# A change to a kernel

A Trainium2 kernel in Tile. Each change is traced through the code before it is run; then its result is given, and at the end why.

## The inputs

From the reference program:

~~~python
D_MODEL = 1024
BATCH = 1
SEQ = 512
DEPTH = 1
DEC_BATCH = 1
DEC_SEQ = 64
PAST_LEN = 256
CHUNK = 64
Q_BLOCK = 128
EPS = 1e-6
SSD_HEADS = 8
SSD_HEAD_DIM = 64
SSD_WIDTH = SSD_HEADS * SSD_HEAD_DIM
SSD_GROUPS = 2
D_STATE = 128
CONV_W = 4
CONV_DIM = SSD_WIDTH + 2 * SSD_GROUPS * D_STATE
MLA_HEADS = 8
QK_NOPE = 64
QK_ROPE = 32
V_HEAD = 64
Q_LORA = 256
KV_LORA = 128
MLA_WIDTH = MLA_HEADS * V_HEAD
ROPE_BASE = 10000.0
MIX_WIDTH = SSD_WIDTH + MLA_WIDTH
S_Z = SSD_WIDTH
S_XBC = S_Z + CONV_DIM
S_DT = S_XBC + SSD_HEADS
S_Q = S_DT + Q_LORA
IN_PROJ = S_Q + KV_LORA + QK_ROPE
D_FF = -(-(8 * D_MODEL) // (3 * 256)) * 256
kernel_name = "hybrid_ssd_mla_streaming_step"
~~~

The reference program's inputs, by name, type and shape:

~~~text
x_prompt: float32 [1, 512, 1024]
x_sample: float32 [1, 64, 1024]
cache_mla_ckv: float32 [1, 1, 256, 128]
cache_mla_krope: float32 [1, 1, 256, 32]
state_ssm: float32 [1, 1, 8, 64, 128]
state_conv: float32 [1, 1, 3, 1024]
w_in: float32 [1, 1024, 1960]
w_uq: float32 [1, 256, 768]
w_uk: float32 [1, 128, 8, 64]
w_uv: float32 [1, 128, 8, 64]
w_out: float32 [1, 1024, 1024]
norm_mix: float32 [1, 1024]
q_norm: float32 [1, 256]
kv_norm: float32 [1, 128]
ssd_norm: float32 [1, 512]
conv_w: float32 [1, 4, 1024]
conv_b: float32 [1, 1024]
dt_bias: float32 [1, 8]
a_log: float32 [1, 8]
d_skip: float32 [1, 8]
norm_ffn: float32 [1, 1024]
w_gate: float32 [1, 1024, 2816]
w_up: float32 [1, 1024, 2816]
w_down: float32 [1, 2816, 1024]
norm_final: float32 [1024]
~~~

## The kernel

This version passes the check below.

~~~python
from contextlib import ExitStack
import numpy as np
import concourse.bacc as bacc
import concourse.bass as bass
import concourse.tile as tile
from concourse import mybir
from concourse.bass_utils import run_bass_kernel_spmd
from concourse._compat import with_exitstack
F32 = mybir.dt.float32
F32R = mybir.dt.float32r
AF = mybir.ActivationFunctionType
ALU = mybir.AluOpType
AX = mybir.AxisListType.X
PSUM = bass.MemoryType.PSUM
DRAM = bass.MemoryType.DRAM
P = 128
D = 1024
KT = D // P
TP, TS = 512, 64
T = TP + TS
TH = T // 2
PAST = 256
NKEY = T + PAST
H = 8
LQ, LKV = 256, 128
NOPE, ROPE, HD = 64, 32, 64
DFF = 2816
FT = DFF // P
FH = FT // 2
EPS = 1e-6
SCALE = (NOPE + ROPE) ** -0.5
UPW = 3 + TP + 3 + TS
LAST = 18
C_NM, C_NF, C_NL, C_QN, C_KN, C_SN = 0, 8, 16, 24, 26, 27
C_CW, C_CB, C_DS, C_DB, C_AL, C_N = 31, 63, 71, 75, 83, 91
WT_XBC, WT_Z = 0, 8
SM_M = 48
@with_exitstack
def hybrid_layer_kernel(ctx: ExitStack, tc: tile.TileContext, a, o):
    nc = tc.nc
    pe, act, dve, pool, sp = nc.tensor, nc.scalar, nc.vector, nc.gpsimd, nc.sync
    def open_pool(name, **kw):
        p = tc.tile_pool(name=name, reuse_waits="tile", **kw)
        return p, p.__enter__()
    def close(p):
        p.__exit__(None, None, None)
    cst = ctx.enter_context(tc.tile_pool(name="cst", bufs=1))
    tpool = ctx.enter_context(tc.tile_pool(name="tpool", bufs=7))
    wpool = ctx.enter_context(tc.tile_pool(name="wpool", bufs=7))
    midp = ctx.enter_context(tc.tile_pool(name="midp", bufs=1))
    cpool = ctx.enter_context(tc.tile_pool(name="cpool", bufs=5))
    a_, apool = open_pool("apool", bufs=4)
    dpool = ctx.enter_context(tc.tile_pool(name="dpool", bufs=1, space=DRAM))
    psA_, psA = open_pool("psA", bufs=2, space=PSUM)
    def slot(pl, tag, name, **kw):
        return pl.tile([P, 2, T], F32, tag=tag, name=name, **kw)
    def tmp(name, w=T):
        return tpool.tile([P, UPW], F32, tag="t", name=name)[:, :w]
    def halves(ap):
        return ap.rearrange("p (a b) -> p a b", a=2)
    par = cst.tile([P, C_N], F32, name="par")
    act.dma_start(par, a["par"])
    act.preload_act_table_set("natural_log_exp_and_others")
    ident = cst.tile([P, P], F32, name="ident")
    upper = cst.tile([P, P], F32, name="upper")
    ones = cst.tile([P, P], F32, name="ones")
    pool.memset(ones, 1.0)
    epsb = cst.tile([P, 1], F32, name="epsb")
    pool.memset(epsb, EPS)
    nepsb = cst.tile([P, 1], F32, name="nepsb")
    pool.memset(nepsb, -0.5 * EPS)
    def col(c):
        return par[:, c : c + 1]
    wout = [wpool]
    def wslot(wp, name, dt=F32):
        return wp.tile([P, 1024], dt, tag="w", name=name)
    def split_weights(raw, name, wp=None):
        n = raw.shape[1]
        hi, lo = (wslot(wp or wout[0], f"{z}_{name}", F32R)[:, :n] for z in ("wh", "wl"))
        act.copy(hi, raw)
        dve.tensor_tensor(lo, raw, hi.bitcast(F32), ALU.subtract)
        return hi, lo
    def weights(src, n, name):
        raw = wslot(wpool, f"wr_{name}")
        sp.dma_start(raw[:, :n], src)
        return split_weights(raw[:, :n], name)
    def product(ps, terms, n, start=True, stop=True, m=P):
        last = len(terms) - 1
        for k, ((whi, wlo), (xhi, xlo)) in enumerate(terms):
            for i, (w, x) in enumerate(((whi, xhi), (whi, xlo), (wlo, xhi))):
                for hf in range(2):
                    pe.matmul(
                        ps[:m, hf, :n], w, x[:, hf * n : (hf + 1) * n],
                        start=start and k == 0 and i == 0, stop=stop and k == last and i == 2,
                    )
    def wk(w, k, m=P):
        return tuple(z[:, k * m : (k + 1) * m] for z in w)
    def hilo(s):
        r = s.bitcast(F32R)
        return r[:, 0], r[:, 1]
    def split_scaled(s, src, g):
        act.activation(s.bitcast(F32R)[:, 0], src, AF.Copy if g is None else AF.Identity, scale=1.0 if g is None else g)
        if g is None:
            dve.tensor_tensor(s.bitcast(F32R)[:, 1], src, s[:, 0], ALU.subtract)
        else:
            dve.scalar_tensor_tensor(s.bitcast(F32R)[:, 1], src, g, s[:, 0], ALU.mult, ALU.subtract)
    def sum_squares(ssq, src, first):
        if first:
            act.activation(ssq, src, AF.Square)
        else:
            q = tmp("sq", src.shape[1])
            act.activation(q, src, AF.Square)
            dve.tensor_tensor(ssq, ssq, q, ALU.add)
    def mm_tile(name):
        return psA.tile([P, 2, 512], F32, tag="mm", name=name)
    def channel_sums(ssq, ps):
        for hf in range(2):
            pe.matmul(ps[:, hf, :TH], ones, ssq[:, hf * TH : (hf + 1) * TH], start=True, stop=True)
        return ps
    def norm_steps(R, src, n, view=lambda z: z, eps=True):
        w = R.shape[1] if len(R.shape) == 2 else T
        y0, nv, u = (view(tmp(f"nr_{z}", w)) for z in "yvu")
        def first():
            act.activation(y0, src, AF.Ln, scale=1.0 / n, bias=epsb if eps else 0.0)
            dve.tensor_scalar(nv, src, -0.5 / n, -0.5 * EPS if eps else 0.0, ALU.mult, ALU.add)
            act.activation(y0, y0, AF.Exp, scale=-0.5)
            act.activation(u, y0, AF.Square)
        def second():
            dve.tensor_tensor(u, u, nv, ALU.mult)
            dve.scalar_tensor_tensor(R, u, 1.5, y0, ALU.add, ALU.mult)
        return first, second, nv
    def norm_half(R, src, n, view=lambda z: z):
        first, second, nv = norm_steps(R, src, n, view)
        first()
        second()
        return nv
    def norm_factor(R, ps, n):
        norm_half(halves(R), ps[:, :, :TH], n, halves)
    NF = 3
    psS_, psS = open_pool("psS", bufs=1, space=PSUM)
    st_, st = open_pool("st", bufs=3, side="right")
    xs = []
    ssq = tmp("ssq_x")
    R1 = cst.tile([P, T], F32, name="R1")
    R1h = halves(R1)
    pss = [psS.tile([P, 2, 512], F32, name=f"ps_first{i}") for i in range(2)] + [mm_tile("ps_first2")]
    warm = mm_tile("ps_warm")
    for i in range(8):
        pe.matmul(warm[:, 0, :P], ones, ones, start=True, stop=True)
    xsd, bc, sz = (midp.tile([P, 4, T], F32, tag=z, name=z) for z in ("xsd", "bc", "sz"))
    xrs = []
    for k in range(KT):
        xr = (xsd, bc)[k // 4][:, k % 4]
        xrs.append(xr)
        sp.dma_start(xr, a["xT"][:, k])
        wr = st.tile([P, NF * P], F32, tag="raw", name=f"wr_first{k}", bufs=KT)
        wh = st.tile([P, NF * P], F32R, tag="hi", name=f"wh_first{k}")
        wl = st.tile([P, NF * P], F32R, tag="lo", name=f"wl_first{k}")
        sp.dma_start(wr, a["w_first"][:, k])
        s = slot(apool, "a1" if k < 4 else "a2", f"xs{k}")
        xs.append(hilo(s))
        split_scaled(s, xr, col(C_NM + k))
        (dve.tensor_copy if k == 0 else act.copy)(wh, wr)
        dve.tensor_tensor(wl, wr, wh.bitcast(F32), ALU.subtract)
        sum_squares(ssq, xr, k == 0)
        if k == KT - 1:
            with tc.high_priority(60):
                norm_factor(R1, channel_sums(ssq, mm_tile("ps_norm")), D)
        for i in range(NF):
            product(pss[i], [(wk((wh, wl), i), xs[k])], TH, start=k == 0, stop=k == KT - 1)
    close(st_)
    ck_, ckp = open_pool("ckp", bufs=1, side="right")
    ckv = ckp.tile([P, 2, NKEY], F32R, name="ckv")
    krall = ckp.tile([ROPE, NKEY], F32, name="krall")
    Rq = ckp.tile([P, T], F32, name="Rq")
    Rqh = halves(Rq)
    qk_, qkp = open_pool("qkp", bufs=2, side="right")
    rot_, rotp = open_pool("rotp", bufs=1, side="right")
    ckf = slot(cpool, "c", "ckf").rearrange("p a b -> p (a b)")[:, :NKEY]
    ssy = R1
    sp.dma_start(ident, a["ident"])
    sp.dma_start(ckf[:, T:], a["cache_ckvT"])
    ckr = tmp("ckr")
    dve.tensor_tensor(halves(ckr), pss[0][:, :, :TH], R1h, ALU.mult)
    cq = slot(cpool, "c", "cq")
    cs = slot(cpool, "c", "cos_sin")
    sp.dma_start(cs, a["cos_sin"])
    ssq2, ssk = tmp("ssq2"), tmp("ssk")
    for k in range(2):
        dve.tensor_tensor(halves(cq[:, k]), pss[1 + k][:, :, :TH], R1h, ALU.mult)
    close(psS_)
    psB_, psb = open_pool("psB", bufs=2, space=PSUM)
    def small_ps(tag, name):
        return psb.tile([P, 512], F32, tag=tag, name=name)
    def norm_ps():
        return psb.tile([P, 2, 512], F32, tag="nm", name="ps_norm", bufs=1)
    def in_tile(t, m=P):
        w = weights(a["w_in"][t][:, : KT * m], KT * m, f"in{t}")
        ps = mm_tile(f"ps_in{t}")
        product(ps, [(wk(w, k, m), xs[k]) for k in range(KT)], TH, m=m)
        return ps[:m, :, :TH]
    k1, k2, kr1, kr2, kt, rr0, rr1, qt0, qt1 = (
        rotp.tile([P, T], F32, name=z) for z in ("k1", "k2", "kr1", "kr2", "kt", "rr0", "rr1", "qt0", "qt1")
    )
    wsm = rotp.tile([P, KT, SM_M], F32, name="w_small")
    sp.dma_start(wsm, a["w_small"])
    dve.tensor_tensor(wsm, wsm, par[:, C_NM : C_NM + KT].unsqueeze(2).to_broadcast([P, KT, SM_M]), ALU.mult)
    pss_ = mm_tile("ps_small")[:, 0, :TH]
    for k in range(KT):
        for hf in range(2):
            pe.matmul(
                pss_[64 * hf : 64 * hf + SM_M], wsm[:, k], xrs[k][:, hf * TH : (hf + 1) * TH],
                start=k == 0, stop=k == KT - 1,
            )
    for hf in range(2):
        cols = slice(hf * TH, (hf + 1) * TH)
        for z, r0, n in ((k1, 0, 24), (k2, 32, 16)):
            r = slice(64 * hf + r0, 64 * hf + r0 + n)
            dve.tensor_tensor(z[0:n, cols], pss_[r], R1[r, cols], ALU.mult)
    sum_squares(ssk, ckr, True)
    for k in range(2):
        sum_squares(ssq2, cq[:, k], k == 0)
    Rk = tmp("Rk")
    norm_factor(Rk, channel_sums(ssk, norm_ps()), LKV)
    norm_factor(Rq, channel_sums(ssq2, norm_ps()), LQ)
    dve.tensor_scalar(Rq, Rq, SCALE, None, ALU.mult)
    dve.scalar_tensor_tensor(ckf[:, :T], ckr, col(C_KN), Rk, ALU.mult, ALU.mult)
    pool.dma_start(o["ckvT"], ckf[:, :T])
    act.copy(ckv[:, 0], ckf)
    dve.tensor_tensor(ckv[:, 1], ckf, ckv.bitcast(F32)[:, 0], ALU.subtract)
    cqn = []
    for k in range(2):
        s = slot(cpool, "c", f"cqn{k}")
        split_scaled(s, cq[:, k], col(C_QN + k))
        cqn.append(hilo(s))
    sp.dma_start(upper, a["upper"])
    NCH = 5
    NC8 = NCH * H
    g1 = lambda name, w=NC8: cst.tile([P, w], F32, name=name)
    ch = lambda z: z.rearrange("p (c h) -> p c h", h=H)
    dt, e, s1, qq, acc = g1("dt"), g1("sp_e"), g1("sp_s"), g1("sp_q"), g1("sp_a")
    ea, dA, cum, ncum = g1("ea", H), g1("dA"), g1("cum"), g1("ncum")
    cumT = cst.tile([NC8, P], F32, name="cumT")
    cumD = dpool.tile([NC8, P], F32, name="cumD")
    def step_sizes():
        pdt = small_ps("sc", "ps_dt")
        for c in range(NCH):
            n = P if c < 4 else TS
            pe.transpose(pdt[:n, c * 24 : c * 24 + 24], k1[0:24, c * P : c * P + n], ident[:24, :24])
        pool.memset(dt, 0.0)
        dv = pdt[:, : 24 * NCH].rearrange("p (c h) -> p c h", h=24)[:, :, 16:24]
        dve.tensor_copy(ch(dt)[:, :4], dv[:, :4])
        dve.tensor_copy(ch(dt)[:TS, 4], dv[:TS, 4])
        dve.tensor_tensor(ch(dt), ch(dt), par[:, C_DB : C_DB + H].unsqueeze(1).to_broadcast([P, NCH, H]), ALU.add)
        act.activation(e, dt, AF.Abs)
        act.activation(e, e, AF.Exp, scale=-1.0)
        dve.tensor_scalar(s1, e, 2.0, None, ALU.add)
        dve.reciprocal(s1, s1)
        dve.tensor_tensor(s1, s1, e, ALU.mult)
        dve.tensor_tensor(qq, s1, s1, ALU.mult)
        dve.tensor_scalar(acc, qq, 1.0 / 15, None, ALU.mult)
        for d in (13, 11, 9, 7, 5, 3):
            dve.scalar_tensor_tensor(acc, acc, 1.0 / d, qq, ALU.add, ALU.mult)
        dve.scalar_tensor_tensor(acc, acc, 1.0, s1, ALU.add, ALU.mult)
        dve.tensor_scalar(dt, dt, 0.0, None, ALU.max)
        dve.scalar_tensor_tensor(dt, acc, 2.0, dt, ALU.mult, ALU.add)
        pool.memset(dt[TS:, 4 * H :], 0.0)
        act.activation(ea, par[:, C_AL : C_AL + H], AF.Exp)
        dve.scalar_tensor_tensor(ch(dA), ch(dt), -1.0, ea.unsqueeze(1).to_broadcast([P, NCH, H]), ALU.mult, ALU.mult)
    def step_sums():
        pcum = small_ps("sc", "ps_cum")
        pe.matmul(pcum[:, :NC8], upper, dA, start=True, stop=True)
        dve.tensor_copy(cum, pcum[:, :NC8])
        dve.tensor_scalar(ncum, pcum[:, :NC8], -1.0, None, ALU.mult)
    def step_rows():
        pct = small_ps("sc", "ps_cumT")
        pe.transpose(pct[:NC8, :P], cum, ident)
        dve.tensor_copy(cumT, pct[:NC8, :P])
        pool.dma_start(cumD, cumT)
    hcw = cst.tile([P, 40], F32, name="hcw")
    dve.tensor_scalar(hcw, par[:, C_CW : C_CW + 40], 0.5, None, ALU.mult)
    hist = cst.tile([P, 8, 3], F32, name="hist")
    sp.dma_start(hist, a["state_convT"])
    nconv = cst.tile([P, 8, 6], F32, name="nconv")
    def conv_tile(t):
        ps = in_tile(WT_XBC + t)
        up = tmp(f"up{t}", UPW)
        pool.memset(up[:, 0:3], 0.0)
        act.copy(up[:, 3 + TP : 6 + TP], hist[:, t])
        dve.tensor_tensor(up[:, 3 : 3 + TH], ps[:, 0], R1[:, :TH], ALU.mult)
        dve.tensor_tensor(up[:, 3 + TH : 3 + TP], ps[:, 1, : TP - TH], R1[:, TH:TP], ALU.mult)
        dve.tensor_tensor(up[:, 6 + TP :], ps[:, 1, TP - TH :], R1[:, TP:], ALU.mult)
        pool.tensor_copy(nconv[:, t, 0:3], up[:, TP : TP + 3])
        pool.tensor_copy(nconv[:, t, 3:6], up[:, UPW - 3 :])
        n = UPW - 3
        acc = tmp(f"cacc{t}", n)
        act.activation(acc, up[:, 0:n], AF.Identity, scale=hcw[:, 4 * t : 4 * t + 1], bias=hcw[:, 32 + t : 33 + t])
        for j in range(1, 4):
            dve.scalar_tensor_tensor(acc, up[:, j : j + n], hcw[:, 4 * t + j : 4 * t + j + 1], acc, ALU.mult, ALU.add)
        th = tmp(f"cth{t}", n)
        act.activation(th, acc, AF.Tanh)
        dst = (xsd, bc)[t // 4][:, t % 4]
        dve.scalar_tensor_tensor(dst[:, :TP], th[:, :TP], 1.0, acc[:, :TP], ALU.add, ALU.mult)
        dve.scalar_tensor_tensor(dst[:, TP:], th[:, TP + 3 :], 1.0, acc[:, TP + 3 :], ALU.add, ALU.mult)
    def k_rope():
        kr = (kr1, kr2)
        c16, s16 = cs[0:16, 0], cs[0:16, 1]
        for i, (f, g, op) in enumerate(((c16, s16, ALU.subtract), (s16, c16, ALU.add))):
            dve.tensor_tensor(kr[i][0:16], k1[0:16], f, ALU.mult)
            dve.tensor_tensor(kt[0:16], k2[0:16], g, ALU.mult)
            dve.tensor_tensor(kr[i][0:16], kr[i][0:16], kt[0:16], op)
            pool.dma_start(krall[i * 16 : i * 16 + 16, :T], kr[i][0:16])
        pool.dma_start(krall[:, T:], a["cache_kropeT"])
        pool.dma_start(o["kropeT"], krall[:, :T])
    rrp = []
    def q_rope():
        w = weights(a["w_uqr"], 512, "uqr")
        rr = (rr0, rr1)
        for i in range(2):
            ps = mm_tile(f"ps_qr{i}")
            product(ps, [(wk(w, 2 * i + k), cqn[k]) for k in range(2)], TH)
            dve.tensor_tensor(halves(rr[i]), ps[:, :, :TH], Rqh, ALU.mult)
        s = slot(cpool, "c", "rrp")
        u = qt0
        dve.tensor_tensor(s[:, 0], rr[0], cs[:, 0], ALU.mult)
        dve.tensor_tensor(u, rr[1], cs[:, 1], ALU.mult)
        dve.tensor_tensor(s[:, 0], s[:, 0], u, ALU.subtract)
        u = qt1
        dve.tensor_tensor(s[:, 1], rr[0], cs[:, 1], ALU.mult)
        dve.tensor_tensor(u, rr[1], cs[:, 0], ALU.mult)
        dve.tensor_tensor(s[:, 1], s[:, 1], u, ALU.add)
        rrp.append(s)
    for i, t in enumerate((4, 5, 6, 7, 0, 1, 2, 3)):
        conv_tile(t)
        if i == 1:
            step_sizes()
        if i == 3:
            step_sums()
        if i == 2:
            k_rope()
        if i == 4:
            step_rows()
        if i == 6:
            q_rope()
    close(rot_)
    close(psB_)
    close(psA_)
    psQ_, psq = open_pool("psQ", bufs=3, space=PSUM)
    psH_, psh = open_pool("psH", bufs=2, space=PSUM)
    def bank(tag, name):
        return (psq if tag == "sc" else psh).tile([P, 512], F32, tag=tag, name=name, bufs={"sc": 3, "pp": 3, "hm": 2}[tag])
    def product_halves(terms, n, name, evac):
        for hf in range(2):
            ps = bank("hm", f"{name}_{hf}")
            cols = slice(hf * n, (hf + 1) * n)
            for k, ((whi, wlo), (xhi, xlo)) in enumerate(terms):
                for i, (w, x) in enumerate(((whi, xhi), (whi, xlo), (wlo, xhi))):
                    pe.matmul(
                        ps[:, :n], w, x[:, cols], start=k == 0 and i == 0, stop=k == len(terms) - 1 and i == 2,
                    )
            evac(ps[:, :n], cols)
    def z_tile(t):
        w = weights(a["w_in"][WT_Z + t], 1024, f"z{t}")
        zh, th = tmp(f"zh{t}"), tmp(f"zt{t}")
        def evac(ps, cols):
            dve.scalar_tensor_tensor(zh[:, cols], ps, 0.5, R1[:, cols], ALU.mult, ALU.mult)
        product_halves([(wk(w, k), xs[k]) for k in range(KT)], TH, f"ps_z{t}", evac)
        act.activation(th, zh, AF.Tanh)
        dve.scalar_tensor_tensor(sz[:, t], th, 1.0, zh, ALU.add, ALU.mult)
    z_tile(0)
    ssd_, sd = open_pool("ssd", bufs=2, side="right")
    hs = sd.tile([P, 512], F32, tag="hT", name="h_s0", bufs=3)
    sp.dma_start(hs, a["state_ssmT"])
    def chunk_a(c):
        L = P if c < 4 else TS
        t0 = c * P
        tk = slice(t0, t0 + L)
        cb = sd.tile([P, H, P], F32, tag="cumb", name=f"cumb{c}")
        sp.dma_start(cb, cumD[c * H : c * H + H].unsqueeze(0).to_broadcast([P, H, P]))
        el = sd.tile([P, H], F32, tag="el", name=f"el{c}")
        act.activation(el, cb[:, :, L - 1], AF.Exp)
        ecp = sd.tile([P, 4, P], F32, tag="ecp", name=f"ecp{c}")
        for j in range(2):
            src = cumD[c * H : c * H + H].rearrange("(a b) l -> a b l", b=2)[:, j]
            sp.dma_start(ecp[64 * j : 64 * j + 64], src.unsqueeze(0).to_broadcast([64, 4, P]))
        px = bank("sc", f"ps_x{c}")
        for t in range(4):
            pe.transpose(px[:L, t * P : t * P + P], xsd[:, t, tk], ident)
        xdt = sd.tile([P, 512], F32, tag="xdt", name=f"xdt{c}")
        dve.tensor_tensor(
            xdt[:L].rearrange("p (h q) -> p h q", h=H), px[:L].rearrange("p (h q) -> p h q", h=H),
            dt[:L, c * H : c * H + H].unsqueeze(2).to_broadcast([L, H, HD]), ALU.mult,
        )
        pb = bank("sc", f"ps_b{c}")
        for g in range(2):
            pe.transpose(pb[:L, g * P : g * P + P], bc[:, g, tk], ident)
            pe.matmul(pb[:L, 256 + g * P : 256 + g * P + L], bc[:, g, tk], bc[:, 2 + g, tk], start=True, stop=True)
        bt = sd.tile([P, 256], F32, tag="bt", name=f"bt{c}")
        act.copy(bt[:L], pb[:L, :256])
        pool.affine_select(
            out=cb[:L, :, :L], in_=cb[:L, :, :L], pattern=[[0, H], [1, L]], compare_op=ALU.is_ge, fill=-1e30,
            base=0, channel_multiplier=-1,
        )
        E = sd.tile([P, H, P], F32, tag="E", name=f"E{c}")
        for h in range(H):
            act.activation(E[:L, h, :L], cb[:L, h, :L], AF.Exp, bias=ncum[:L, c * H + h : c * H + h + 1])
        act.activation(ecp[:, :, :L], ecp[:, :, :L], AF.Exp)
        xw = sd.tile([P, 512], F32, tag="xw", name=f"xw{c}")
        dve.tensor_tensor(
            xw[:L].rearrange("p (h q) -> p h q", h=H), xdt[:L].rearrange("p (h q) -> p h q", h=H),
            E[:L, :, L - 1].unsqueeze(2).to_broadcast([L, H, HD]), ALU.mult,
        )
        for g in range(2):
            dve.tensor_tensor(
                E[:L, 4 * g : 4 * g + 4, :L], E[:L, 4 * g : 4 * g + 4, :L],
                pb[:L, 256 + g * P : 256 + g * P + L].unsqueeze(1).to_broadcast([L, 4, L]), ALU.mult,
            )
        return c, L, tk, ecp, el, xdt, bt, xw, E
    def chunk_b(pre, hT):
        c, L, tk, ecp, el, xdt, bt, xw, wts = pre
        yv = xsd[:, :, tk]
        py = bank("pp", f"ps_y{c}")
        for p in range(4):
            for j in range(2):
                h = 2 * p + j
                pe.matmul(
                    py[64 * j : 64 * j + 64, p * P : p * P + L], xdt[:L, h * HD : (h + 1) * HD], wts[:L, h, :L],
                    start=True, stop=True,
                )
        for t in range(4):
            dve.scalar_tensor_tensor(
                xsd[:, t, tk], xsd[:, t, tk], col(C_DS + t), py[:, t * P : t * P + L], ALU.mult, ALU.add,
            )
        if hT is not None:
            pi = bank("pp", f"ps_i{c}")
            for p in range(4):
                pe.matmul(pi[:, p * P : p * P + L], hT[:, p * P : p * P + P], bc[:, 2 + p // 2, tk], start=True, stop=True)
            dve.tensor_tensor(ecp[:, :, :L], pi.rearrange("p (t l) -> p t l", t=4)[:, :, :L], ecp[:, :, :L], ALU.mult)
            dve.tensor_tensor(yv, yv, ecp[:, :, :L], ALU.add)
        pst = bank("pp", f"ps_s{c}")
        for g in range(2):
            pe.matmul(pst[:, g * 256 : g * 256 + 256], bt[:L, g * P : g * P + P], xw[:L, g * 256 : g * 256 + 256], start=True, stop=True)
        hn = sd.tile([P, 512], F32, tag="hT", name=f"h_{c}", bufs=3)
        if hT is None:
            act.copy(hn, pst)
        else:
            hv = lambda z: z.rearrange("p (h q) -> p h q", h=H)
            dve.tensor_tensor(hv(hn), hv(hT), el.unsqueeze(2).to_broadcast([P, H, HD]), ALU.mult)
            dve.tensor_tensor(hn, hn, pst, ALU.add)
        return hn
    def gate(c):
        L = P if c < 4 else TS
        tk = slice(c * P, c * P + L)
        yv = xsd[:, :, tk]
        dve.tensor_tensor(yv, yv, sz[:, :, tk], ALU.mult)
        q = tmp(f"ysq{c}", 4 * L).rearrange("p (t l) -> p t l", t=4)
        act.activation(q, yv, AF.Square)
        dve.tensor_reduce(ssy[:, tk], q.rearrange("p t l -> p l t"), AX, ALU.add)
    KTILES = [(i * P, P) for i in range(4)] + [(TP, TS), (T, P), (T + P, P)]
    V = []
    def v_tiles():
        wuv = weights(a["w_uv"], 512, "uv")
        for i, (k0, n) in enumerate(KTILES):
            if i % 2 == 0:
                vs = slot(apool, "a2", f"V{i}")
            V.append(vs[:, i % 2, :512])
            ps = bank("hm", f"ps_v{i}")
            chi, clo = ckv[:, 0, k0 : k0 + n], ckv[:, 1, k0 : k0 + n]
            for j, (l, r) in enumerate(((chi, wuv[0]), (chi, wuv[1]), (clo, wuv[0]))):
                pe.matmul(ps[:n], l, r, start=j == 0, stop=j == 2)
            if i % 2:
                act.copy(V[i][:n], ps[:n])
            else:
                dve.tensor_copy(V[i][:n], ps[:n])
    def pair_proj(p):
        w = weights(a["w_pair"][p], 384, f"pair{p}")
        qs = qkp.tile([96, 2, T], F32, tag="qs", name=f"qs{p}")
        ks = qkp.tile([96, 2, NKEY], F32, tag="ks", name=f"ks{p}")
        for j in range(2):
            h = 2 * p + j
            for i in range(2):
                sp.dma_start(qs[64 + 16 * i : 80 + 16 * i, j], rrp[0][h * 16 : h * 16 + 16, i])
        sp.dma_start(ks[64:96], krall.unsqueeze(1).to_broadcast([ROPE, 2, NKEY]))
        def evac_q(ps, cols):
            for j in range(2):
                r = slice(64 * j, 64 * j + 64)
                dve.tensor_tensor(qs[0:64, j, cols], ps[r], Rq[r, cols], ALU.mult)
        def evac_k(ps, cols):
            for j in range(2):
                act.copy(ks[0:64, j, cols], ps[64 * j : 64 * j + 64])
        product_halves([(wk(w, k), cqn[k]) for k in range(2)], TH, f"ps_q{p}", evac_q)
        product_halves([(wk(w, 2), (ckv[:, 0], ckv[:, 1]))], NKEY // 2, f"ps_k{p}", evac_k)
        return qs, ks
    z_tile(1)
    pre_s = chunk_a(4)
    z_tile(2)
    pre = chunk_a(0)
    hs = chunk_b(pre_s, hs)
    sp.dma_start(o["ssm_sT"], hs)
    hT, qks = None, {}
    for c in range(4):
        nxt = chunk_a(c + 1) if c < 3 else None
        hT = chunk_b(pre, hT)
        pre = nxt
        if c == 0:
            z_tile(3)
            tc.keep_in_program_order(act.preload_act_table_set("natural_log_exp_and_others"))
        gate((4, 0, 1, 2)[c])
        if c == 1:
            v_tiles()
            qks[0] = pair_proj(0)
    sp.dma_start(o["ssm_pT"], hT)
    sp.dma_start(o["convT"], nconv)
    close(ssd_)
    att_, ap_ = open_pool("att", bufs=2, side="right")
    def scores(p, i, qk):
        qs, ks = qk
        q0, scs = i * P, []
        if i < 4:
            nk = q0 + P
            for j in range(2):
                s = bank("sc", f"sc{p}_{i}_{j}")
                pe.matmul(s[:, :nk], qs[:, j, q0 : q0 + P], ks[:, j, :nk], start=True, stop=True)
                dve.memset(s[0:64, nk - 64 : nk], -1e30)
                scs.append(s)
        else:
            nk = TS + PAST
            s = bank("sc", f"sc{p}_s")
            for j in range(2):
                pe.matmul(s[64 * j : 64 * j + 64, :nk], qs[:, j, TP:], ks[:, j, TP:], start=True, stop=True)
            scs.append(s)
        prs = []
        mx = ap_.tile([P, 2], F32, tag="mx", name="mx", bufs=4)
        sm = ap_.tile([P, 2], F32, tag="sm", name="sm", bufs=4)
        for j, s in enumerate(scs):
            pr = ap_.tile([P, 512], F32, tag="pr", name=f"pr_{p}_{i}_{j}", bufs=5)
            dve.tensor_reduce(mx[:, j : j + 1], s[:, :nk], AX, ALU.max, negate=True)
            act.activation(pr[:, :nk], s[:, :nk], AF.Exp, bias=mx[:, j : j + 1], accum_out=sm[:, j : j + 1])
            dve.reciprocal(sm[:, j : j + 1], sm[:, j : j + 1])
            if j:
                dve.tensor_tensor(pr[:, :nk], pr[:, :nk], sm[:, 1:2].to_broadcast([P, nk]), ALU.mult)
            else:
                dve.tensor_scalar(pr[:, :nk], pr[:, :nk], sm[:, 0:1], None, ALU.mult)
            prs.append(pr)
        return prs
    def values(p, i, prs, ocat):
        n = P if i < 4 else TS
        blocks = [(b, b * P, P) for b in range(i + 1)] if i < 4 else [(0, 0, TS), (1, TS, P), (2, TS + P, P)]
        pts = []
        for j, pr in enumerate(prs):
            pp = bank("pp", f"pt{p}_{i}_{j}")
            pt = ap_.tile([P, 512], F32, tag="pt", name=f"pts{p}_{i}_{j}", bufs=3)
            for b, k0, kn in blocks:
                pe.transpose(pp[:kn, b * P : b * P + P], pr[:, k0 : k0 + kn], ident)
            if i < 4:
                w = (i + 1) * P
                if j:
                    dve.tensor_copy(pt[:, :w], pp[:, :w])
                else:
                    act.copy(pt[:, :w], pp[:, :w])
            else:
                act.copy(pt[:TS, :P], pp[:TS, :P])
                dve.tensor_copy(pt[:, P : 3 * P], pp[:, P : 3 * P])
            pts.append(pt)
        pv = bank("pp", f"pv{p}_{i}")
        for b, k0, kn in blocks:
            for j in range(2):
                h = 2 * p + j
                vt = b if i < 4 else 4 + b
                rhs = pts[j][:kn, b * P : b * P + P] if i < 4 else pts[0][:kn, b * P + j * TS : b * P + j * TS + TS]
                pe.matmul(
                    pv[64 * j : 64 * j + 64, :n], V[vt][:kn, h * HD : (h + 1) * HD], rhs,
                    start=b == 0, stop=b == len(blocks) - 1,
                )
        q = slice(i * P, i * P + n)
        act.copy(ocat.bitcast(F32R)[:, 0, q], pv[:, :n])
        dve.tensor_tensor(ocat.bitcast(F32R)[:, 1, q], pv[:, :n], ocat[:, 0, q], ALU.subtract)
    w_o = {}
    def out_half(hf, t, cat):
        if t % 2 == 0:
            w_o[hf] = weights(a["w_out"][hf, t // 2], 1024, f"out{hf}_{t}")
        w = tuple(z[:, t % 2 * 512 : t % 2 * 512 + 512] for z in w_o[hf])
        def evac(ps, cols):
            dve.tensor_tensor(x2[t][:, cols], ps, x2[t][:, cols], ALU.add)
        product_halves([(wk(w, k), cat[k]) for k in range(4)], TH, f"ps_o{hf}_{t}", evac)
    cat_y, cat_o, x2, x2t = [], [], [], []
    def norm_y():
        gate(3)
        Ry = tmp("Ry")
        ps = [bank("hm", f"ps_ny{hf}") for hf in range(2)]
        for hf in range(2):
            pe.matmul(ps[hf][:, :TH], ones, ssy[:, hf * TH : (hf + 1) * TH], start=True, stop=True)
            norm_half(Ry[:, hf * TH : (hf + 1) * TH], ps[hf][:, :TH], 512)
        for t in range(4):
            dve.scalar_tensor_tensor(xsd[:, t], xsd[:, t], col(C_SN + t), Ry, ALU.mult, ALU.mult)
            s = slot(apool, "a1", f"cat_y{t}")
            split_scaled(s, xsd[:, t], None)
            cat_y.append(hilo(s))
    def fill_out(ts):
        for t in ts:
            out_half(0, t, cat_y)
    units = [(p, i) for p in range(4) for i in (2,3,4,1,0)]
    pend = []
    norm_y()
    qks[1] = pair_proj(1)
    ocs = {}
    fills = {}
    for n, (p, i) in enumerate(units):
        if i == 2 and 0 < p < 3:
            qks[p + 1] = pair_proj(p + 1)
        if i == 3:
            ocs[p] = slot(cpool, "c", f"cat_o{p}")
            cat_o.append(hilo(ocs[p]))
        pend.append((p, i, scores(p, i, qks[p])))
        if len(pend) > 2:
            q = pend.pop(0)
            values(*q, ocs[q[0]])
        if n == 2:
            for i2, tag in enumerate(("bc", "sz")):
                z = midp.tile([P, 4, T], F32, tag=tag, name=f"x2_{i2}")
                sp.dma_start(z, a["xT"][:, 4 * i2 : 4 * i2 + 4])
                x2t.append(z)
                x2 += [z[:, j] for j in range(4)]
        if n >= 4 and n % 2 == 0:
            fill_out([n // 2 - 2])
    for q in pend:
        values(*q, ocs[q[0]])
    close(att_)
    close(qk_)
    close(ck_)
    close(a_)
    w2pool = ctx.enter_context(tc.tile_pool(name="w2pool", bufs=11, reuse_waits="tile"))
    xop = ctx.enter_context(tc.tile_pool(name="xop", bufs=1, reuse_waits="tile"))
    fz = midp.tile([P, 4, T], F32, tag="xsd", name="fz")
    ss2, ss3 = fz[:, 0], fz[:, 1]
    R2, R2h = R1, R1h
    XB11, XB21, XB22, XT1, XT3, XT2, XT4 = range(7)
    xops = []
    def x_operands(kp):
        z = xop.tile([P, 2, 7, TH], F32, name=f"xop{kp}")
        zr = z.bitcast(F32R)
        e, d, t13, t24 = (tmp(f"xv{kp}_{i}").rearrange("p (a b) -> p a b", a=2) for i in range(4))
        for i, v in enumerate((e, d)):
            act.activation(v, halves(x2[2 * kp + i]), AF.Identity, scale=col(C_NF + 2 * kp + i))
        dve.tensor_tensor(t13[:, 0], e[:, 1], e[:, 0], ALU.subtract)
        dve.tensor_tensor(t13[:, 1], e[:, 1], d[:, 1], ALU.subtract)
        dve.tensor_tensor(t24[:, 0], d[:, 1], t13[:, 0], ALU.subtract)
        dve.tensor_tensor(t24[:, 1], d[:, 0], t24[:, 0], ALU.subtract)
        for v, r in ((e[:, :1], XB11), (d, XB21), (t13, XT1), (t24, XT2)):
            r = slice(r, r + v.shape[1])
            act.copy(zr[:, 0, r], v)
            dve.tensor_tensor(zr[:, 1, r], v, z[:, 0, r], ALU.subtract)
        xops.append(zr)
    def gu_weights(f):
        r1, r2, s1, s2 = (wslot((w2pool, wpool)[f > 0], f"gu{f}_{z}") for z in range(4))
        sp.dma_start(r2, a["w_gu"][f, :, 1])
        gu_dma.append(sp.dma_start(r1, a["w_gu"][f, :, 0]).ins)
        l, r = (lambda z: z[:, :512]), (lambda z: z[:, 512:])
        dve.tensor_tensor(l(s1), l(r2), r(r2), ALU.add)
        dve.tensor_tensor(l(s2), l(r2), l(r1), ALU.subtract)
        dve.tensor_tensor(r(s1), l(s1), l(r1), ALU.subtract)
        dve.tensor_tensor(r(s2), r(r1), r(s1), ALU.subtract)
        a22 = wslot(w2pool, f"gu{f}_a22", F32R)
        act.copy(l(a22), r(r2))
        out = {"A22": (l(a22), r(a22))}
        for names, w in (("A11", "A12"), r1), (("S1", "S2"), s1), (("S3", "S4"), s2):
            w = split_weights(w, f"gu{f}_{names[0]}", wp=w2pool)
            for i, n in enumerate(names):
                out[n] = tuple(z[:, 512 * i : 512 * i + 512] for z in w)
        dve.tensor_tensor(r(a22), r(r2), l(a22).bitcast(F32), ALU.subtract)
        return out
    gu_dma = []
    w_gu = {0: gu_weights(0)}
    for t in range(KT):
        if t == 6:
            with tc.issue_after(gu_dma[0]):
                out_half(1, t, cat_o)
        else:
            out_half(1, t, cat_o)
        if t < 6:
            sum_squares(ss2, x2[t], t == 0)
        if t % 2:
            x_operands(t // 2)
    for t in (6, 7):
        sum_squares(ss2, x2[t], False)
    PRODUCTS = (("A11", XB11), ("A12", XB21), ("S4", XB22), ("A22", XT4), ("S1", XT1), ("S2", XT2), ("S3", XT3))
    def block_product(ps, w, i, kps=range(4), first=True, last=True, onto=False):
        n, xi = PRODUCTS[i - 1]
        for kp in kps:
            (whi, wlo), x = wk(w[n], kp), xops[kp][:, :, xi]
            for j, (p, q) in enumerate(((whi, x[:, 0]), (whi, x[:, 1]), (wlo, x[:, 0]))):
                pe.matmul(
                    ps, p, q, start=not onto and first and kp == kps[0] and j == 0,
                    stop=onto or (last and kp == kps[-1] and j == 2), skip_group_check=onto,
                )
    def fbank(tag, name):
        return bank(tag, name)[:, :TH]
    prod, Ri = {}, fz[:, 2]
    HC = [slice(hf * TH, (hf + 1) * TH) for hf in range(2)]
    def combine(i, ps, g, u):
        gl, gr, ul, ur = g[:, :TH], g[:, TH:], u[:, :TH], u[:, TH:]
        if i == 1:
            act.copy(gl, ps)
            return
        for out, other in {6: ((ul, gl),), 2: ((gl, gl),), 5: ((ur, ul),), 3: ((gr, ur),), 7: ((ur, ur), (ul, ul)), 4: ((ul, ul),)}[i]:
            dve.tensor_tensor(out, other, ps, ALU.add)
    ORDER = (1, 6, 2, 5, 3, 7, 4)
    def gu_first():
        f, w = 0, w_gu.pop(0)
        g, u = tmp(f"g{f}"), tmp(f"u{f}")
        b = [fbank(tag, f"ps_p0_{i}") for tag, i in zip(("sc", "pp", "sc", "pp", "sc", "pp", "hm"), ORDER)]
        for kp in range(3):
            for ps, i in zip(b, ORDER):
                block_product(ps, w, i, [kp], kp == 0, False)
        for ps, i in zip(b, ORDER):
            block_product(ps, w, i, [3], False)
            combine(i, ps, g, u)
        for hf in range(2):
            ps = fbank("hm", "ps_n2")
            pe.matmul(ps, ones, ss2[:, hf * TH : (hf + 1) * TH], start=True, stop=True)
            cols = HC[hf]
            nv = norm_half(R2[:, cols], ps, D)
            act.mul(ss3[:, cols], nv, -2.0 * D * EPS / P)
            dve.scalar_tensor_tensor(Ri[:, cols], nv, -2.0, R2[:, cols], ALU.mult, ALU.mult)
        dve.tensor_tensor(g, g, R2, ALU.mult)
        finish(f, g, u)
    def finish(f, g, u):
        act.activation(g, g, AF.Silu)
        dve.tensor_tensor(u, u, g, ALU.mult)
        s = slot(cpool, "c", f"pr{f}")
        split_scaled(s, u, None)
        prod[f] = hilo(s)
    def gu_steps(f):
        w = w_gu.pop(f) if f in w_gu else gu_weights(f)
        g, u = tmp(f"g{f}"), tmp(f"u{f}")
        gl, gr, ul, ur = g[:, :TH], g[:, TH:], u[:, :TH], u[:, TH:]
        x, y, z = fbank("sc", f"ps_x{f}"), fbank("pp", f"ps_y{f}"), fbank("pp", f"ps_z{f}")
        def m1():
            block_product(x, w, 1)
            act.copy(gl, x)
        def m6():
            block_product(x, w, 6, onto=True)
            act.copy(ul, x)
        def m7():
            block_product(z, w, 7)
            act.copy(ur, z)
        def m2():
            block_product(y, w, 2)
            dve.tensor_tensor(gl, y, gl, ALU.add)
            dve.tensor_tensor(gl, gl, R2[:, :TH], ALU.mult)
        def m5():
            block_product(x, w, 5, onto=True)
            dve.tensor_tensor(ur, x, ur, ALU.add)
        def m4():
            block_product(z, w, 4, onto=True)
            dve.tensor_tensor(ul, z, ul, ALU.add)
        def m3():
            block_product(x, w, 3, onto=True)
            dve.tensor_tensor(gr, x, R2[:, TH:], ALU.mult)
            finish(f, g, u)
        return m1, (m4, m3), (m6, m7, m2, m5)
    wout[0] = w2pool
    def down_terms(fs, t):
        w = weights(a["w_down"][t][:, fs[0] * P : (fs[-1] + 1) * P], len(fs) * P, f"d{fs[0]}_{t}")
        return [(wk(w, k), prod[f]) for k, f in enumerate(fs)]
    def down_half(ps, terms, cols, first=True, last=True):
        for k, ((whi, wlo), (xhi, xlo)) in enumerate(terms):
            for i, (w, x) in enumerate(((whi, xhi), (whi, xlo), (wlo, xhi))):
                pe.matmul(
                    ps, w, x[:, cols], start=first and k == 0 and i == 0, stop=last and k == len(terms) - 1 and i == 2,
                )
    def down(fs):
        for t in range(KT):
            terms = down_terms(fs, t)
            for hf, cols in enumerate(HC):
                ps = fbank(("hm", "sc", "pp")[(2 * t + hf) % 3], f"ps_d{fs[0]}_{t}")
                down_half(ps, terms, cols)
                if fs[0] == 0:
                    dve.tensor_tensor(x2[t][:, cols], x2[t][:, cols], Ri[:, cols], ALU.mult)
                dve.tensor_tensor(x2[t][:, cols], ps, x2[t][:, cols], ALU.add)
    CUTS = (0, 5, 10, 14, LAST, FT)
    PARTS = tuple(range(i, j) for i, j in zip(CUTS, CUTS[1:]))
    gu_first()
    late = ()
    for part in PARTS:
        for f in part:
            if f:
                first, rest, middle = gu_steps(f)
                for step in (first, *late, *middle):
                    step()
                late = rest
            if f == part[0] and f:
                for step in late:
                    step()
                late = ()
                down(prev)
        prev = part
    for step in late:
        step()
    tc.keep_in_program_order(act.preload_act_table_set("natural_log_exp_and_others"))
    NL = len(prev)
    wd = [weights(a["w_dlast"][i], 1024, f"dl{i}") for i in range(NL)]
    def last_terms(t):
        return [(wk(wd[(t * NL + k) // KT], (t * NL + k) % KT), prod[f]) for k, f in enumerate(prev)]
    R3 = R1
    sql = tmp("sq_last")
    parts = [slice(0, 320), slice(320, T)]
    def lbank(tag, name, i):
        return bank(tag, name)[:, : parts[i].stop - parts[i].start]
    def add(t, i, ps):
        y = x2[t][:, parts[i]]
        dve.tensor_tensor(y, ps, y, ALU.add)
    def tile_sums(t, i):
        cols = parts[i]
        if t < KT - 1:
            sum_squares(ss3[:, cols], x2[t][:, cols], False)
            act.activation(x2[t][:, cols], x2[t][:, cols], AF.Identity, scale=col(C_NL + t))
        else:
            act.activation(sql[:, cols], x2[t][:, cols], AF.Square)
    def sums(i, pn, k):
        pe.matmul(pn, ones, (ss3, sql)[k][:, parts[i]], start=k == 0, stop=k == 1)
    def outs(i, ts):
        for t in ts:
            y, r = x2[t][:, parts[i]], R3[:, parts[i]]
            if t == KT - 1:
                dve.scalar_tensor_tensor(y, y, col(C_NL + t), r, ALU.mult, ALU.mult)
            else:
                (pool if t < (5, 2)[i] else dve).tensor_tensor(y, y, r, ALU.mult)
            if t % 2:
                (sp if t < 4 else act).dma_start(
                    o["yT"][:, t - 1 : t + 1, parts[i]], x2t[t // 4][:, t % 4 - 1 : t % 4 + 1, parts[i]]
                )
    ps = [lbank(tag, f"ps_l0_{t}", 0) for t, tag in enumerate(("hm", "hm", "sc", "pp"))]
    for t in range(4):
        down_half(ps[t], last_terms(t)[:-1], parts[0], True, False)
    for t in range(4):
        down_half(ps[t], last_terms(t)[-1:], parts[0], False, True)
        add(t, 0, ps[t])
        tile_sums(t, 0)
    for t in range(4, KT):
        p = lbank(("hm", "sc", "pp")[t % 3], f"ps_l0_{t}", 0)
        down_half(p, last_terms(t), parts[0])
        add(t, 0, p)
        tile_sums(t, 0)
    pn = lbank("pp", "ps_n3_0", 0)
    sums(0, pn, 0)
    sums(0, pn, 1)
    first, second, _ = norm_steps(R3[:, parts[0]], pn, D, eps=False)
    first()
    second()
    outs(0, (0, 2, 3, 1, 4, 5, 6, 7))
    for t in range(KT - 1):
        p = lbank(("hm", "sc", "pp")[t % 3], f"ps_l1_{t}", 1)
        down_half(p, last_terms(t), parts[1])
        add(t, 1, p)
        tile_sums(t, 1)
    with tc.manual_schedule(engines={pe.engine, dve.engine, pool.engine, act.engine}):
        p, pn = lbank("hm", "ps_l1_7", 1), lbank("pp", "ps_n3_1", 1)
        down_half(p, last_terms(KT - 1), parts[1])
        sums(1, pn, 0)
        add(KT - 1, 1, p)
        tile_sums(KT - 1, 1)
        sums(1, pn, 1)
        first, second, _ = norm_steps(R3[:, parts[1]], pn, D, eps=False)
        first()
        second()
        outs(1, (0, 2, 3, 1, 4, 5, 6, 7))
    close(psH_)
    close(psQ_)
def _tables():
    inv = (1.0 / (10000.0 ** (np.arange(0, ROPE, 2, dtype=np.float32) / np.float32(ROPE)))).astype(np.float32)
    pos = np.concatenate([np.arange(TP), PAST + np.arange(TS)]).astype(np.float32)
    ang = (pos[None, :] * inv[:, None]).astype(np.float32)
    cs = np.stack([np.cos(ang), np.sin(ang)], axis=1).astype(np.float32)
    return np.tile(cs, (H, 1, 1))
def _layout(v):
    c = np.ascontiguousarray
    f = lambda n: np.asarray(v[n])
    ins = {}
    x = np.concatenate([f("x_prompt")[0], f("x_sample")[0]], axis=0)
    ins["xT"] = c(x.T.reshape(KT, P, T).transpose(1, 0, 2))
    w = f("w_in")[0]
    z0, x0, d0, q0, k0 = 0, 512, 1536, 1544, 1800
    def tile_k(cols):
        m = cols.shape[1]
        r = np.zeros((P, KT * P), cols.dtype)
        r[:, : KT * m] = cols.reshape(KT, P, m).transpose(1, 0, 2).reshape(P, KT * m)
        return r
    sm = np.zeros((D, SM_M), w.dtype)
    sm[:, 0:16] = w[:, k0 + LKV : k0 + LKV + 16]
    sm[:, 32:48] = w[:, k0 + LKV + 16 : k0 + LKV + 32]
    sm[:, 16:24] = w[:, d0 : d0 + H]
    first = [w[:, k0 : k0 + LKV]] + [w[:, q0 + P * i : q0 + P * i + P] for i in range(2)]
    ins["w_first"] = c(np.concatenate(first, axis=1).reshape(KT, P, 3 * P).transpose(1, 0, 2))
    ins["w_small"] = c(sm.reshape(KT, P, SM_M).transpose(1, 0, 2))
    blocks = [w[:, x0 + P * i : x0 + P * i + P] for i in range(8)]
    blocks += [w[:, z0 + P * i : z0 + P * i + P] for i in range(4)]
    ins["w_in"] = np.stack([tile_k(b) for b in blocks])
    wq = f("w_uq")[0].reshape(2, P, H, NOPE + ROPE)
    wuk = f("w_uk")[0].reshape(LKV, H * NOPE)
    nope = wq[..., :NOPE].reshape(2, P, 4, P)
    ins["w_pair"] = c(np.stack([
        np.concatenate([nope[0, :, p], nope[1, :, p], wuk[:, p * P : p * P + P]], axis=1) for p in range(4)
    ]))
    r1 = wq[..., NOPE : NOPE + 16].reshape(2, P, P)
    r2 = wq[..., NOPE + 16 :].reshape(2, P, P)
    ins["w_uqr"] = c(np.concatenate([r1[0], r1[1], r2[0], r2[1]], axis=1))
    ins["w_uv"] = c(f("w_uv")[0].reshape(LKV, H * HD))
    ins["w_out"] = c(f("w_out")[0].reshape(2, 4, P, 4, 2, P).transpose(0, 3, 2, 4, 1, 5).reshape(2, 4, P, 1024))
    g = f("w_gate")[0].reshape(KT, P, FT, P).transpose(2, 1, 0, 3)
    u = f("w_up")[0].reshape(KT, P, FT, P).transpose(2, 1, 0, 3)
    eo = lambda z: np.concatenate([z[:, :, 0::2].reshape(FT, P, 512), z[:, :, 1::2].reshape(FT, P, 512)], axis=2)
    ins["w_gu"] = c(np.stack([eo(g), eo(u)], axis=2))
    dl = f("w_down")[0].reshape(FT, P, KT, P)[LAST:]
    ins["w_dlast"] = c(dl.transpose(2, 0, 1, 3).reshape(FT - LAST, KT, P, P).transpose(0, 2, 1, 3).reshape(FT - LAST, P, KT * P))
    ins["w_down"] = c(f("w_down")[0].reshape(FT, P, KT, P)[:LAST].transpose(2, 1, 0, 3).reshape(KT, P, LAST * P))
    ins["cache_ckvT"] = c(f("cache_mla_ckv")[0, 0].T)
    ins["cache_kropeT"] = c(f("cache_mla_krope")[0, 0].T)
    ins["state_ssmT"] = c(f("state_ssm")[0, 0].reshape(H * HD, P).T)
    ins["state_convT"] = c(f("state_conv")[0, 0].T.reshape(8, P, 3).transpose(1, 0, 2))
    chan = lambda z: z.reshape(-1, P).T
    ins["par"] = c(np.concatenate([
        chan(f("norm_mix")[0]), chan(f("norm_ffn")[0]), chan(f("norm_final")), chan(f("q_norm")[0]),
        chan(f("kv_norm")[0]), chan(f("ssd_norm")[0]),
        f("conv_w")[0].T.reshape(8, P, 4).transpose(1, 0, 2).reshape(P, 32),
        chan(f("conv_b")[0]), chan(np.repeat(f("d_skip")[0], HD)),
        np.tile(f("dt_bias")[0], (P, 1)), np.tile(f("a_log")[0], (P, 1)),
    ], axis=1))
    ins["cos_sin"] = _tables()
    ins["ident"] = np.eye(P, dtype=np.float32)
    ins["upper"] = np.triu(np.ones((P, P), np.float32))
    return ins
_OUTS = {
    "yT": (P, KT, T), "ckvT": (LKV, T), "kropeT": (ROPE, T), "ssm_pT": (P, 512), "ssm_sT": (P, 512), "convT": (P, 8, 6),
}
def kernel(**inputs):
    ins = _layout(inputs)
    nc = bacc.Bacc("TRN2", target_bir_lowering=False, num_devices=1)
    a = {n: nc.dram_tensor(f"in_{n}", z.shape, mybir.dt.from_np(z.dtype), kind="ExternalInput").ap() for n, z in ins.items()}
    o = {n: nc.dram_tensor(f"out_{n}", s, F32, kind="ExternalOutput").ap() for n, s in _OUTS.items()}
    with tile.TileContext(nc, schedule_with_timeline_sim=True) as tc:
        hybrid_layer_kernel(tc, a, o)
    r = run_bass_kernel_spmd(nc, [{f"in_{n}": z for n, z in ins.items()}], core_ids=[0]).results[0]
    g = {n: np.asarray(r[f"out_{n}"]) for n in _OUTS}
    y = g["yT"].transpose(2, 1, 0).reshape(T, D)
    conv = g["convT"].transpose(2, 1, 0).reshape(6, 8 * P)
    ssm = lambda z: z.T.reshape(1, 1, H, HD, P)
    return tuple(np.ascontiguousarray(z) for z in (
        y[None, :TP], y[None, TP:],
        g["ckvT"].T[None, None, :TP], g["kropeT"].T[None, None, :TP], ssm(g["ssm_pT"]), conv[None, None, :3],
        g["ckvT"].T[None, None, TP:], g["kropeT"].T[None, None, TP:], ssm(g["ssm_sT"]), conv[None, None, 3:],
    ))
~~~

## The check

Each version is built for the chip and then run in the instruction-level simulator with its race detector on. The run must end, and the outputs must be finite and agree with the reference within bounds. A version can fail by a data race, a semaphore race, a deadlock, NaN or inf, wrong values, a read of memory that it has not written, or a refusal by the build. The simulator fills memory that was never written with NaN and refuses most reads of bytes that still belong to an earlier tile. Tile gives a tile its slot at its first write; tiles of one tag take their slots in the order in which the code first writes them, while other ready work may be reordered; a deadlock over slots is found when the kernel is built. The race detector takes semaphore waits and drains, with what follows from them, as order. Queue order serves between TensorE's matmuls and transposes, except in the row-tile case below; on another engine it does not order a compute instruction's write after an earlier compute instruction's read, whatever the distance. It also counts as data races, when nothing orders them, two engines on one PSUM bank and 32-partition quadrant, reads included; two matmuls from different row tiles of one tiling mode into one bank and quadrant; and two Pool instructions in which different Q7 cores both read or both write the same 16 partitions, the cores being counted from each operand's start partition. A wait on an engine's compute instruction covers its earlier compute instructions. Most reads of SBUF or PSUM bytes last written under another tensor's name are refused, padding included.

## Change 1, to the kernel above

~~~diff
--- before.py
+++ after.py
@@ -810,61 +810,94 @@
     def add(t, i, ps):
         y = x2[t][:, parts[i]]
         dve.tensor_tensor(y, ps, y, ALU.add)
-    def tile_sums(t, i):
-        cols = parts[i]
-        if t < KT - 1:
-            sum_squares(ss3[:, cols], x2[t][:, cols], False)
-            act.activation(x2[t][:, cols], x2[t][:, cols], AF.Identity, scale=col(C_NL + t))
+    def gain(t, i):
+        y = x2[t][:, parts[i]]
+        act.activation(y, y, AF.Identity, scale=col(C_NL + t))
+    def outs(i, t, r, rp):
+        y = x2[t][:, parts[i]]
+        if t == KT - 1:
+            dve.scalar_tensor_tensor(y, y, col(C_NL + t), r, ALU.mult, ALU.mult)
+        elif t in POOLS[i]:
+            pool.tensor_tensor(y, y, rp, ALU.mult)
         else:
-            act.activation(sql[:, cols], x2[t][:, cols], AF.Square)
-    def sums(i, pn, k):
-        pe.matmul(pn, ones, (ss3, sql)[k][:, parts[i]], start=k == 0, stop=k == 1)
-    def outs(i, ts):
-        for t in ts:
-            y, r = x2[t][:, parts[i]], R3[:, parts[i]]
-            if t == KT - 1:
-                dve.scalar_tensor_tensor(y, y, col(C_NL + t), r, ALU.mult, ALU.mult)
-            else:
-                (pool if t < (5, 2)[i] else dve).tensor_tensor(y, y, r, ALU.mult)
-            if t % 2:
-                (sp if t < 4 else act).dma_start(
-                    o["yT"][:, t - 1 : t + 1, parts[i]], x2t[t // 4][:, t % 4 - 1 : t % 4 + 1, parts[i]]
-                )
+            dve.tensor_tensor(y, y, r, ALU.mult)
+    def send(i, t):
+        (sp if t < 4 else act).dma_start(
+            o["yT"][:, t : t + 2, parts[i]], x2t[t // 4][:, t % 4 : t % 4 + 2, parts[i]]
+        )
+    POOLS = ((0, 1, 2, 3), (0, 1))
+    ORDERS = ((0, 4, 1, 5, 2, 6, 3, 7), (0, 2, 3, 1, 4, 5, 6, 7))
     ps = [lbank(tag, f"ps_l0_{t}", 0) for t, tag in enumerate(("hm", "hm", "sc", "pp"))]
     for t in range(4):
         down_half(ps[t], last_terms(t)[:-1], parts[0], True, False)
-    for t in range(4):
-        down_half(ps[t], last_terms(t)[-1:], parts[0], False, True)
-        add(t, 0, ps[t])
-        tile_sums(t, 0)
-    for t in range(4, KT):
-        p = lbank(("hm", "sc", "pp")[t % 3], f"ps_l0_{t}", 0)
-        down_half(p, last_terms(t), parts[0])
+    for t in range(KT):
+        if t < 4:
+            p = ps[t]
+            down_half(p, last_terms(t)[-1:], parts[0], False, True)
+        else:
+            p = lbank(("hm", "sc", "pp")[t % 3], f"ps_l0_{t}", 0)
+            down_half(p, last_terms(t), parts[0])
         add(t, 0, p)
-        tile_sums(t, 0)
-    pn = lbank("pp", "ps_n3_0", 0)
-    sums(0, pn, 0)
-    sums(0, pn, 1)
-    first, second, _ = norm_steps(R3[:, parts[0]], pn, D, eps=False)
-    first()
-    second()
-    outs(0, (0, 2, 3, 1, 4, 5, 6, 7))
-    for t in range(KT - 1):
-        p = lbank(("hm", "sc", "pp")[t % 3], f"ps_l1_{t}", 1)
-        down_half(p, last_terms(t), parts[1])
-        add(t, 1, p)
-        tile_sums(t, 1)
+        if t < KT - 1:
+            sum_squares(ss3[:, parts[0]], x2[t][:, parts[0]], False)
+            gain(t, 0)
+        else:
+            act.activation(sql[:, parts[0]], x2[t][:, parts[0]], AF.Square)
+    W1 = parts[1].stop - parts[1].start
+    W2 = W1 // 2
+    NP = 6
+    def packed(ps, x, start, stop):
+        for hf in range(2):
+            pe.matmul(ps[64 * hf : 64 * hf + 64, :W2], ones[:, :64], x[:, hf * W2 : (hf + 1) * W2], start=start, stop=stop)
+    def done(i, r, rp):
+        for k, t in enumerate(ORDERS[i]):
+            yield lambda: outs(i, t, r, rp)
     with tc.manual_schedule(engines={pe.engine, dve.engine, pool.engine, act.engine}):
-        p, pn = lbank("hm", "ps_l1_7", 1), lbank("pp", "ps_n3_1", 1)
-        down_half(p, last_terms(KT - 1), parts[1])
-        sums(1, pn, 0)
-        add(KT - 1, 1, p)
-        tile_sums(KT - 1, 1)
-        sums(1, pn, 1)
-        first, second, _ = norm_steps(R3[:, parts[1]], pn, D, eps=False)
+        pn0, pn1 = lbank("sc", "ps_n3_0", 0), bank("pp", "ps_n3_1")
+        first, second, _ = norm_steps(pn0, pn0, D, eps=False)
+        q = []
+        sent = [set(), set()]
+        def out(i, k, r, rp):
+            t = ORDERS[i][k]
+            outs(i, t, r, rp)
+            sent[i].add(t)
+            if t ^ 1 in sent[i]:
+                send(i, t & 6)
+        for t in range(KT):
+            p = lbank(("hm", "sc", "pp")[t % 3], f"ps_l1_{t}", 1)
+            down_half(p, last_terms(t), parts[1])
+            if t == 1:
+                for k, z in enumerate((ss3, sql)):
+                    pe.matmul(pn0, ones, z[:, parts[0]], start=k == 0, stop=k == 1)
+                first()
+            add(t, 1, p)
+            if t == 1:
+                second()
+                act.copy(R3[:, parts[0]], pn0)
+            q.append(tmp("sq", W1))
+            act.activation(q[t], x2[t][:, parts[1]], AF.Square)
+            if t < KT - 1:
+                gain(t, 1)
+            if t < NP:
+                pool.tensor_tensor(ss3[:, parts[1]], ss3[:, parts[1]], q[t], ALU.add)
+            if t >= 1:
+                out(0, t - 1, pn0, R3[:, parts[0]])
+        packed(pn1, ss3[:, parts[1]], True, False)
+        for t in range(NP, KT):
+            packed(pn1, q[t], False, t == KT - 1)
+        Rp = tmp("Rp", W2)
+        first, second, _ = norm_steps(Rp, pn1[:, :W2], D, eps=False)
         first()
+        out(0, 7, pn0, R3[:, parts[0]])
         second()
-        outs(1, (0, 2, 3, 1, 4, 5, 6, 7))
+        pr1 = [lbank("sc", f"ps_r3_{z}", 1) for z in range(2)]
+        for z in pr1:
+            for hf in range(2):
+                row = ident[:, 64 * hf : 64 * hf + 1].to_broadcast([P, P])
+                pe.matmul(z[:, hf * W2 : (hf + 1) * W2], row, Rp, start=True, stop=True)
+        act.copy(R3[:, parts[1]], pr1[1])
+        for k in range(KT):
+            out(1, k, pr1[0], R3[:, parts[1]])
     close(psH_)
     close(psQ_)
 def _tables():
~~~

### Trace

1. The single hunk, in order.
- `tile_sums` and `sums` go. `gain` keeps the ScalarE scale of `x2[t]`. `outs` takes a PSUM factor `r` for VectorE and an SBUF factor `rp` for Pool. `send` issues the paired output DMA.
- The part-0 loops merge; banks and tags unchanged.
- `packed` writes column sums into two 64-partition halves of one bank.
- The manual block now holds all of part 1: `pn0` ("sc"), `pn1` ("pp"), `norm_steps(pn0, pn0, ...)` writing PSUM, eight `q` tiles of tag "t", Pool adds into `ss3`, `Rp`, two `pr1` banks ("sc").
- `done` is defined and never called.

2. Part-0 loop. t = 0..3 finish the groups opened with `last_terms(t)[:-1]`; t = 4..7 take "sc", "pp", "hm", "sc". Square precedes `gain` as in `tile_sums`, and t = 7 writes `sql[:, 0:320]`. The values match the old code.

3. "sc" slots (3) in first-write order: l0_2, l0_4, l0_7, then `pn0` (matmul at t = 1), l1_1, l1_4, l1_7, `pr1[0]`, `pr1[1]`. At t = 1 `down_half(p, ...)` comes before the `pn0` matmul, so the corrected order is l0_2, l0_4, l0_7, l1_1, `pn0`, l1_4, l1_7, pr0, pr1.
Under strict rotation l1_7 follows l1_1, pr0 follows `pn0`, pr1 follows l1_4. Does pr0 wait on something behind it? The last reader of `pn0` is `out(0, 7, pn0, ...)`, a VectorE op placed before `second()`, and the pr matmuls need `Rp` from that `second()`. No cycle forms. With a free pool, three live tiles (`pn0`, pr0, pr1) still fit.

4. "pp" slots (3): l0_3, l0_5, l1_2, l1_5, then `pn1`, first written by `packed` after the loop. l1_5 is freed by `add(5, 1, p)`. "hm" (2): l0_0, l0_1, l0_6, l1_0, l1_3, l1_6, each freed by its `add`. Room is sufficient.

5. Tag "t" (7 slots), first writes: `sql`, q0, y0, nv, u (in `first()` at t = 1), q1..q7, then y0', nv', u', `Rp` (first written in `second()`).
- `sql` is last read by the t = 1 matmul; y0, nv, u by `second()` at t = 1; q0..q5 by the Pool add of their own trip; q6, q7 by `packed`.
- Rotation by position: sql 0, q0 1, y0 2, nv 3, u 4, q1 5, q2 6, q3 7 (after `sql`), q4 after q0, q5 after y0, q6 after nv, q7 after u, y0' after q1, nv' after q2, u' after q3, `Rp` after q4.
- Every predecessor is released earlier in program order, so a fixed queue order cannot close a cycle. `tpool` lacks `reuse_waits="tile"`; its meaning is not printed, and no verdict rests on it.
- `sql` is now written only in columns 0:320 and read only there.

6. `norm_steps(pn0, pn0, D, eps=False)`. `w` = 320. `first` reads `pn0` on ScalarE (`Ln`) and VectorE (`tensor_scalar` into nv). `second` runs `scalar_tensor_tensor(R, u, 1.5, y0, ...)` with SBUF inputs and an fp32 PSUM output. The Trainium skill, "PSUM — Partial Sum Buffer", allows VectorE 4-byte writes to PSUM and at most one PSUM tensor input. Here there is none; in `outs` there is one, `r`. The write follows both reads by tile dependency. Later `start=True` groups in that bank overwrite, so the engine-written bytes leak nowhere.

7. Two engines on one bank? `act.copy(R3[:, parts[0]], pn0)` reads `pn0` on ScalarE; `out(0, 0, ...)` is t = 0, a Pool op on `rp`. The first VectorE read of `pn0` is k = 1 (tile 4) at trip 2. Tile serialises same-bank accesses of two engines within one tensor, and `pn0` is one tile. The manual block names four engines and is not a critical section; the `Ln` and `tensor_scalar` pair on one bank needs the same ordering. For part 1, ScalarE reads `pr1[1]` and VectorE `pr1[0]`, two live tiles in separate banks.

8. Pool operands. `POOLS` tiles use `rp` = `R3[...]`, SBUF, written by the `act.copy` before the first `out`. `pool.tensor_tensor(ss3, ss3, q[t])` is SBUF only. All Pool operands start at partition 0 with 128 partitions, so each core keeps its own 16 and no cross-core pair arises. Consecutive adds to `ss3[:, 320:576]` are a read-after-write on one tile, which Tile tracks. `R3` is `R1`, whose earlier readers (`m2`, `m3`) precede the copy through the same tile.

9. Sum of squares, part 1. `ss3[:, 320:576]` holds the eps term from `act.mul(ss3[:, cols], nv, ...)`, plus q0..q5 from Pool; q6 and q7 enter through `packed`. `q[t]` is squared before `gain(t, 1)` on ScalarE, a write after a read of `x2[t]`, tracked like the old pair. Tile 7 takes its gain in `outs`. All eight squares are counted once.

10. `packed` flags. W1 = 256, W2 = 128. hf 0 writes partitions 0:64, hf 1 partitions 64:128, columns 0:128, both with `start=True`. Does the second start clear the first group's bits? The same skill page limits the clear to the quadrants written, and groups in different quadrants of a bank are independent. Quadrants 0–1 and 2–3 are disjoint. Both matmuls contract 128 rows, so they are column tiles of one row tile. `ones[:, :64]` sums all 128 partitions, eps term included. `pn1[:, :128]` is fully written before `first()`.

11. Unpacking. `row = ident[:, 64*hf : 64*hf+1].to_broadcast([P, P])` gives lhsT[k, m] = 1 for k = 64·hf. The output row m equals `Rp[64*hf, :]`: tokens 320..447 for hf 0, 448..575 for hf 1, landing in columns 0:128 and 128:256. The second start clears bits but not data and nothing accumulates. The operand has an ordinary partition step and a zero free step. Whether the builder accepts a zero step on an fp32 stationary operand, the Trainium skill does not say. `ident` lives in `cst` to the end.

12. Outputs and sends. Part 0 order 0,4,1,5,2,6,3,7: k = 0..6 at trips 1..7, k = 7 after the loop. Sends fire at t = 1 (`1 & 6` = 0), 5 (4), 3 (2), 7 (6). Part 1 order 0,2,3,1,4,5,6,7: sends at 3 (2), 1 (0), 5 (4), 7 (6). Slices: t = 2 gives `x2t[0][:, 2:4]`, t = 6 gives `x2t[1][:, 2:4]`. Each DMA follows both scalings in program order, and every pair is sent once per part. `POOLS` and `ORDERS` are bound before any call.

13. Weighing. No slot cycle, unwritten read or wrong sum appears. The riskiest new accesses are the ScalarE and VectorE reads of the `pn0` bank, closed by `pn0` being one tile written in `second()`, and the broadcast stationary `row`, whose values close in step 11 and whose legality no printed line denies. The forecast is a pass.

Verdict before the run: it passes the check (chance of passing: 70 in 100).

### Result

The version passed the check. It also gave the right result on a Trainium2 chip.

## Why change 1 passed

A near version failed with a data race:

~~~text
PsumBankConflict: PSUM bank conflict (core 0): PE WRITE(ps_r3_0_7698) and the earlier PE WRITE(ps_r3_0_7698) both use PSUM bank 1, partitions 0-31, and nothing orders them: the earlier instruction is PE instruction #4517 and engine PE is only synchronized with PE instructions through #4516. PSUM collision: two Tensor Engine matmuls from different row tiles (stationary operands at SBUF partitions 0 and 64, tiling mode 32x128) write the same PSUM bank quadrant (partitions 0-127 and 0-127) without ordering. The PE array runs different row tiles of one tiling mode concurrently; on trn2 this is NRT error 1004 (PSUM_COLLISION) at 4 or more fp32 columns per matmul and silently wrong sums at 1-2 col [cut]
~~~

From that version to this one:

~~~diff
--- before.py
+++ after.py
@@ -894,6 +894,6 @@
         for z in pr1:
             for hf in range(2):
-                r = slice(64 * hf, 64 * hf + 1)
-                pe.matmul(z[:, hf * W2 : (hf + 1) * W2], ones[r], Rp[r], start=True, stop=True)
+                row = ident[:, 64 * hf : 64 * hf + 1].to_broadcast([P, P])
+                pe.matmul(z[:, hf * W2 : (hf + 1) * W2], row, Rp, start=True, stop=True)
         act.copy(R3[:, parts[1]], pr1[1])
         for k in range(KT):
~~~

The riskiest place is the unpacking of `Rp` into each `pr1` bank. Two matmuls write columns 0:128 and 128:256 of one tile on all 128 partitions, with only TensorE queue order between them.

The near version used `ones[r], Rp[r]` with `r = slice(64 * hf, 64 * hf + 1)`, so its one-row operands started at partitions 0 and 64. The message names this: stationary operands at SBUF partitions 0 and 64, tiling mode 32x128, two PE writes of `ps_r3_0` in bank 1, instruction #4517 unordered. The rule stands in the message and in the Trainium skill, "PSUM — Partial Sum Buffer": different row tiles may not access one bank at the same time. The message reports it although the two matmuls write disjoint columns. Both sources give error 1004 at four or more fp32 columns; these matmuls write 128.

The passing line is `row = ident[:, 64 * hf : 64 * hf + 1].to_broadcast([P, P])` with the whole `Rp`. Both operands start at partition 0 and span 128 rows, so both matmuls use the same row tile and queue order serves. The one-hot column selects partition 0 or 64, so the values are those of the near version's intent. `packed` holds likewise: `ones[:, :64]` contracts 128 rows, and its outputs lie in disjoint quadrants. The near version on a chip: not run.

The trace in hindsight. One sentence of step 7 is false as written: the first VectorE read of `pn0` is the `tensor_scalar` in `first()` at trip 1, as step 6 says; tile 4 at trip 2 is only the first VectorE read after the `act.copy`. The ordering argument does not depend on it. Step 11 reached the deciding lines but checked only values and legality; it never asked whether the two matmuls into one `pr1` bank share a row tile. Only step 10 asked that, for `packed`. Step 13 therefore ranked `pn0` and the broadcast's legality as riskiest and missed what `row` prevents. Step 3 corrected its own order: l1_1 precedes `pn0`.

The result settles two doubts: the build accepts the zero free step on the fp32 stationary `row`, with right values on the chip, and same-bank reads of `pn0` stay ordered inside `manual_schedule`. Step 7 rested on an assumption about `manual_schedule`; step 5 flagged `reuse_waits` as unprinted.

To carry over. When a change adds two matmuls that write one PSUM bank and quadrant, compare the start partitions and row counts of their operands: short operands at partitions 0 and 64 are different row tiles, and in one tiling mode TensorE queue order does not separate them. A full 128-row operand with a one-hot column selects the same partition inside one row tile.
